# A change to a kernel

A Trainium2 kernel in Tile. Each change is traced through the code before it is run; then its result is given, and at the end why.

## The inputs

From the reference program:

~~~python
D_MODEL = 1024
BATCH = 1
SEQ = 512
DEPTH = 2
N_MIXERS = 3
N_SSD_LAYERS = (DEPTH + 2) // N_MIXERS
N_S5_LAYERS = (DEPTH + 1) // N_MIXERS
N_DSA_LAYERS = DEPTH // N_MIXERS
NORM_EPS = 1e-6
FFN_DIM = 2816
SSD_INNER = 2 * D_MODEL
SSD_HEAD_DIM = 64
SSD_HEADS = SSD_INNER // SSD_HEAD_DIM
SSD_GROUPS = 8
SSD_HEADS_PER_GROUP = SSD_HEADS // SSD_GROUPS
SSD_STATE = 128
SSD_CONV = 4
SSD_CONV_DIM = SSD_INNER + 2 * SSD_GROUPS * SSD_STATE
SSD_PROJ = SSD_INNER + SSD_CONV_DIM + SSD_HEADS
SCAN_CHUNK_MAX = 256
S5_GROUP_WIDTH = 16
S5_GROUPS = D_MODEL // S5_GROUP_WIDTH
S5_STATE = 64
ATTN_HEADS = 16
ATTN_HEAD_DIM = D_MODEL // ATTN_HEADS
IDX_HEADS = 8
IDX_DIM = 64
TOPK_MAX = 256
QUERY_BLOCK = 128
ROPE_THETA = 10000.0
DSA_Q = ATTN_HEADS * ATTN_HEAD_DIM
DSA_PROJ = DSA_SPLITS[-1] + IDX_HEADS
kernel_name = "hybrid_ssd_s5_dsa_macaron"
~~~

The reference program's inputs, by name, type and shape:

~~~text
x: float32 [1, 512, 1024]
ffn1_norm: float32 [2, 1024]
ffn1_w_in: float32 [2, 1024, 5632]
ffn1_w_out: float32 [2, 2816, 1024]
mix_norm: float32 [2, 1024]
ffn2_norm: float32 [2, 1024]
ffn2_w_in: float32 [2, 1024, 5632]
ffn2_w_out: float32 [2, 2816, 1024]
ssd_in_proj: float32 [1, 1024, 6176]
ssd_conv_w: float32 [1, 4, 4096]
ssd_conv_b: float32 [1, 4096]
ssd_dt_bias: float32 [1, 32]
ssd_a_log: float32 [1, 32]
ssd_d: float32 [1, 32]
ssd_gate_norm: float32 [1, 2048]
ssd_out_proj: float32 [1, 2048, 1024]
s5_b_re: float32 [1, 64, 64, 16]
s5_b_im: float32 [1, 64, 64, 16]
s5_c_re: float32 [1, 64, 16, 64]
s5_c_im: float32 [1, 64, 16, 64]
s5_lam_re: float32 [1, 64, 64]
s5_lam_im: float32 [1, 64, 64]
s5_log_step: float32 [1, 64]
s5_d: float32 [1, 1024]
s5_glu_w: float32 [1, 1024, 2048]
s5_glu_b: float32 [1, 2048]
dsa_in_proj: float32 [0, 1024, 1736]
dsa_out_proj: float32 [0, 1024, 1024]
final_norm: float32 [1024]
~~~

## The kernel

This version passes the check below. Parts that the changes do not touch are left out, as marked.

~~~python
import math
from contextlib import ExitStack
import concourse.bass as bass
import concourse.tile as tile
from concourse import mybir
from concourse.masks import make_identity
from concourse._compat import with_exitstack
F32 = mybir.dt.float32
F32R = mybir.dt.float32r
I32 = mybir.dt.int32
AF = mybir.ActivationFunctionType
OP = mybir.AluOpType
AX = mybir.AxisListType
T = 512
D = 1024
KD = 8
FF = 2816
FT = 22
# ... lines 19 to 22 left out
MAN = {mybir.EngineType.PE}
STAGES = ["f1_0", "ssd", "f2_0", "f1_1", "s5", "f2_1"]
@with_exitstack
def trunk_kernel(ctx, tc, x, ffn1_norm, ffn1_w_in, ffn1_w_out, mix_norm, ffn2_norm, ffn2_w_in, ffn2_w_out,
# ... lines 27 to 30 left out
    V, S, G, PE = nc.vector, nc.scalar, nc.gpsimd, nc.tensor
    const = ctx.enter_context(tc.tile_pool(name="const", bufs=1))
    wpool = ctx.enter_context(tc.tile_pool(name="wpool", bufs=3))
    hpool = ctx.enter_context(tc.tile_pool(name="hpool", bufs=8))
    work = ctx.enter_context(tc.tile_pool(name="work", bufs=2))
    psum = ctx.enter_context(tc.tile_pool(name="psum", bufs=4, space=bass.MemoryType.PSUM))
    dram = ctx.enter_context(tc.tile_pool(name="dram", bufs=1, space=bass.MemoryType.DRAM))
    def mm_ps():
        return psum.tile([128, 512], F32, tag="mm", name="mm", bufs=4)
    def aux_ps():
        return psum.tile([128, 512], F32, tag="aux", name="aux", bufs=4)
    def paced(dst, src):
        tc.keep_in_program_order(nc.sync.dma_start(dst, src))
    def rows_ap(src, r0, n, w=128):
        return bass.AP(tensor=src.tensor, offset=src.offset + r0 * w, ap=[[w, n], [1, w]])
# ... lines 46 to 56 left out
    xT = [const.tile([128, T], F32, name=f"xT{d}") for d in range(KD)]
    pre_es, xin_es = ExitStack(), ExitStack()
    pre = pre_es.enter_context(tc.tile_pool(name="pre0", bufs=2))
    xin = xin_es.enter_context(tc.tile_pool(name="xin", bufs=1))
    xt4 = xin.tile([128, 4, D], F32, name="xt4")
    def x_in(j, eng):
        js = slice(j * 256, j * 256 + 256)
        tc.keep_in_program_order(eng.dma_start(xt4[:, :, js], x[0].rearrange("(t p) d -> p t d", p=128)[:, :, js]))
    vrow = [xin.tile([n, 128], F32, name=f"vrow{i}") for i, n in enumerate((104, 128, 18, 16))]
    cols = [const.tile([128, v.shape[0]], F32, name=f"cols{i}") for i, v in enumerate(vrow)]
    C = {"f1": (3, 0), "cw": (1, 0), "sd": (2, 0), "dtb": (2, 16), "al": (2, 17)}
    def cols_of(i):
        n = vrow[i].shape[0]
        p = aux_ps()
        PE.transpose(p[:, :n], vrow[i], ident[0:n, 0:n])
# ... lines 72 to 76 left out
    for nm, src, n in (("mix", mix_norm, 16), ("f2", ffn2_norm, 16), ("fin", final_norm, 8),
                       ("gn", ssd_gate_norm, 16), ("cb", ssd_conv_b, 32), ("gb", s5_glu_b, 16)):
        G.dma_start(vrow[0][r:r + n], rows_ap(src, 0, n))
        C[nm] = (0, r)
        r += n
    G.dma_start(vrow[1], rows_ap(ssd_conv_w, 0, 128))
    sdr = xin.tile([16, 2], F32, name="sdr")
    G.dma_start(sdr, rows_ap(ssd_d, 0, 16, 2))
    for i, src in enumerate((ssd_dt_bias, ssd_a_log)):
        G.dma_start(vrow[2][16 + i:17 + i].rearrange("a (q h) -> a q h", q=4),
                    bass.AP(tensor=src.tensor, offset=src.offset, ap=[[32, 1], [0, 4], [1, 32]]))
# ... lines 88 to 91 left out
    def col(nm, j=0, n=1):
        i, r0 = C[nm]
        return cols[i][:, r0 + j:r0 + j + n]
    def both(*fs):
        return lambda: [f() for f in fs]
    def newton_rsqrt(ps4, n, scale):
        v = work.tile([128, 16], F32, name="nw_v")[:, :n]
        hv = work.tile([128, 16], F32, name="nw_h")[:, :n]
        y = work.tile([128, 16], F32, name="nw_y")[:, :n]
        a = work.tile([128, 16], F32, name="nw_a")[:, :n]
        V.tensor_scalar(v, ps4, scale, EPS, op0=OP.mult, op1=OP.add)
        V.tensor_scalar(hv, v, -0.5, None, op0=OP.mult)
        V.tensor_scalar(a.bitcast(I32), v.bitcast(I32), 1, None, op0=OP.logical_shift_right)
        V.tensor_scalar(y.bitcast(I32), a.bitcast(I32), -1, 0x5f3759df, op0=OP.mult, op1=OP.add)
        for _ in range(3):
# ... lines 107 to 110 left out
    def compact_sum(accs, p=None, first=True, last=True):
        p = p or aux_ps()
        for i, acc in enumerate(accs):
            for c in range(4):
                for q in range(4):
                    PE.matmul(p[q * 32:(q + 1) * 32, c:c + 1], acc[:, c * 128 + q * 32:c * 128 + q * 32 + 32],
                              ones[:, 0:1], start=first and i == 0 and c == 0, stop=last and i == len(accs) - 1,
                              skip_group_check=True)
        return p
    def bcast_rows(y4):
        p = aux_ps()
        for c in range(4):
            PE.transpose(p[:, c * 128:(c + 1) * 128], y4[:, c:c + 1].to_broadcast([128, 128]), ident)
        return p
    class Prep:
        def __init__(self, kind, gain, sink=None):
            self.kind, self.gain, self.sink = kind, gain, sink
            self.H, self.L = [None] * KD, [None] * KD
            self.acc = None
            self.later = []
        def square(self, d):
            sq = work.tile([128, T], F32, name="sq")
            S.activation(sq, xT[d], AF.Square)
            if d == 0:
                self.acc = work.tile([128, T], F32, name="acc", bufs=1)
                V.tensor_copy(self.acc, sq)
            elif d < KD - 1:
                V.tensor_tensor(self.acc, self.acc, sq, op=OP.add)
            else:
                self.sq = sq
        def take(self, d):
            g = col(self.gain[0], self.gain[1] + d)
            if self.kind == "hilo":
                h = hpool.tile([128, T], F32R, name="hH")
                S.activation(h, xT[d], AF.Copy, scale=g)
                lo = hpool.tile([128, T], F32R, name="hL")
                V.scalar_tensor_tensor(lo, xT[d], g, h.bitcast(F32), op0=OP.mult, op1=OP.subtract)
                self.H[d], self.L[d] = h, lo
                self.square(d)
            else:
                self.square(d)
                self.later.append(self.sink(d, g))
        def sums(self):
            self.ps = compact_sum([self.acc, self.sq])
        def flush(self):
            while self.later:
                self.later.pop(0)()
# ... lines 158 to 164 stand in the diff
        i = (eng or nc.sync).dma_start(st, src.rearrange("(k p) c -> p k c", p=128))
        return st, i
    def load_w(src, kt, eng=None):
        return split_w(fetch_w(src, kt, eng)[0], kt)
    def split_w(st, kt):
        hi = wpool.tile([128, KD, 128], F32R, name="whi", bufs=3)[:, :kt]
        S.copy(hi, st)
        lo = wpool.tile([128, KD, 128], F32R, name="wlo", bufs=3)[:, :kt]
        V.tensor_tensor(lo, st, hi.bitcast(F32), op=OP.subtract)
        return hi, lo
    def proj(ps, w, H, L, first=True, last=True):
        hi, lo = w
        n = len(H)
        for k in range(n):
            PE.matmul(ps, hi[:, k], H[k], start=first and k == 0, stop=False)
            PE.matmul(ps, hi[:, k], L[k], start=False, stop=False)
            PE.matmul(ps, lo[:, k], H[k], start=False, stop=last and k == n - 1)
    def ffn(pr, w_in, w_out, nxt, fill=(), ready=(), done=(), pad=0):
        fill, ready, done = list(fill), list(ready), list(done)
        def pop():
            if fill:
                fill.pop(0)()
        with tc.tile_pool(name="ffn", bufs=2) as fp:
            if pad:
                fp.tile([128, pad // 4], F32, name="pad", bufs=1)
            for a, b in PARTS:
                AH, AL = [], []
                for f in range(a, b):
                    if done:
                        pg, pu = done.pop(0)
                    else:
                        pg, pu = mm_ps(), mm_ps()
                        wg = ready.pop(0) if ready else load_w(w_in[:, f * 128:(f + 1) * 128], KD)
                        proj(pg, wg, pr.H, pr.L)
                        if f == 0:
                            pr.sums()
                        wu = ready.pop(0) if ready else load_w(w_in[:, FF + f * 128:FF + (f + 1) * 128], KD)
                        proj(pu, wu, pr.H, pr.L)
                        if f == 0:
                            pr.finish()
                    gt = fp.tile([128, T], F32, name="gt")
                    V.tensor_tensor(gt, pg, pr.rbc, op=OP.mult)
                    S.activation(gt, gt, AF.Silu)
                    up = fp.tile([128, T], F32, name="up")
                    V.tensor_tensor(up, pu, pr.rbc, op=OP.mult)
                    V.tensor_tensor(up, up, gt, op=OP.mult)
                    ah = fp.tile([128, T], F32R, name="ah", bufs=8)
                    S.copy(ah, up)
                    al = fp.tile([128, T], F32R, name="al", bufs=8)
                    V.tensor_tensor(al, up, ah.bitcast(F32), op=OP.subtract)
                    AH.append(ah)
                    AL.append(al)
                    pop()
                for d in range(KD):
                    po = mm_ps()
                    proj(po, load_w(w_out[a * 128:b * 128, d * 128:(d + 1) * 128], b - a), AH, AL)
                    V.scalar_tensor_tensor(xT[d], po, 0.5, xT[d], op0=OP.mult, op1=OP.add)
                    if b == FT:
                        nxt.flush()
                        nxt.take(d)
                    pop()
            while fill:
                fill.pop(0)()
        nxt.flush()
# ... lines 229 to 234 stand in the diff
            sc = es.enter_context(tc.tile_pool(name="ssdc", bufs=1))
            sp = es.enter_context(tc.tile_pool(name="ssd", bufs=2))
            sp.tile([128, 24], F32, name="pad", bufs=1)
            def dec2():
                m = sp.tile([128, 2, T], F32, name="dec")
                return m[:, 0], m[:, 1]
            wd = wpool.tile([128, KD, 128], F32, name="wst", bufs=4)
            nc.sync.dma_start(wd[:, :, 0:32], w_in[:, 6144:6176].rearrange("(k p) c -> p k c", p=128))
            for q in range(1, 4):
                G.tensor_copy(wd[:, :, q * 32:(q + 1) * 32], wd[:, :, 0:32])
            pd = mm_ps()
            proj(pd, split_w(wd, KD), pr.H, pr.L)
            pr.sums()
            pf = mm_ps()
            proj(pf, load_w(w_in[:, 4096:4224], KD), pr.H, pr.L)
            pr.finish()
            v = sp.tile([128, T], F32, name="y")
            V.tensor_tensor(v, pd, pr.rbc, op=OP.mult)
            V.tensor_scalar(v, v, col("dtb"), None, op0=OP.add)
            ax, ex = dec2()
            V.scalar_tensor_tensor(ax, v, -1.0, v, op0=OP.mult, op1=OP.max)
            S.activation(ex, ax, AF.Exp, scale=-1.0)
            w1 = sp.tile([128, T], F32, name="cv")
            V.tensor_scalar(w1, ex, 1.0, None, op0=OP.add)
            ln = sp.tile([128, T], F32, name="y")
            S.activation(ln, w1, AF.Ln)
            rw, dt = dec2()
            S.activation(rw, ln, AF.Exp, scale=-1.0)
            V.scalar_tensor_tensor(w1, w1, -1.0, ex, op0=OP.add, op1=OP.subtract)
            V.tensor_tensor(w1, w1, rw, op=OP.mult)
            V.scalar_tensor_tensor(dt, v, 0.0, ln, op0=OP.max, op1=OP.add)
            V.tensor_tensor(dt, dt, w1, op=OP.subtract)
            acol = sc.tile([128, 1], F32, name="acol")
            S.activation(acol, col("al"), AF.Exp)
            V.tensor_scalar(acol, acol, -1.0, None, op0=OP.mult)
            dA = sp.tile([128, T], F32, name="y")
# ... lines 271 to 291 left out
            def cs_rows(dst, h, parts):
                n = dst.shape[-1]
                G.dma_start(dst, bass.AP(tensor=d_cs.tensor, offset=d_cs.offset + h * T + T - n,
                                         ap=[[0, parts]] + [[T, k] for k in dst.shape[1:-1]] + [[1, n]]))
# ... lines 296 to 299 left out
            def dt_tok():
                ptk = aux_ps()
                for c in range(4):
                    PE.transpose(ptk[:, c * 128:(c + 1) * 128], pack[:, c * 128:(c + 1) * 128], ident)
                V.tensor_copy(tok.rearrange("p a b -> p (a b)"), ptk)
                pds = aux_ps()
                PE.matmul(pds[:, :128], ones[0:32], dd.rearrange("p a b -> p (a b)"), start=True, stop=True)
                V.tensor_copy(decS.rearrange("p a b -> p (a b)"), pds[:, :128])
            def conv(ct):
                c0 = 2048 + ct * 128
                p = pf
                if ct != 16:
                    p = mm_ps()
                    proj(p, load_w(w_in[:, c0:c0 + 128], KD), pr.H, pr.L)
                raws.append(raws.pop(0))
                raw = raws[0]
                V.tensor_tensor(raw[:, 4:], p, pr.rbc, op=OP.mult)
                cv = sp.tile([128, T], F32, name="cv")
                S.activation(cv, raw[:, 1:T + 1], AF.Copy, scale=col("cw", ct))
                for j in range(1, 4):
                    V.scalar_tensor_tensor(cv, raw[:, 1 + j:T + 1 + j], col("cw", j * 32 + ct), cv, op0=OP.mult,
                                           op1=OP.add)
                return cv
            def silu(cv, ct, nm):
                o = sp.tile([128, T], F32, name=nm)
                S.activation(o, cv, AF.Silu, bias=col("cb", ct))
                return o
            raws = [sc.tile([128, T + 4], F32, name=f"raw{i}") for i in range(2)]
            for raw in raws:
# ... lines 329 to 331 left out
            def pop():
                if pend:
                    pend.pop(0)()
            def out_rows(a, b, last=False):
                for d in range(KD):
                    po = mm_ps()
                    proj(po, load_w(w_out[a * 128:b * 128, d * 128:(d + 1) * 128], b - a), YH[a:b], YL[a:b])
                    V.tensor_tensor(xT[d], po, xT[d], op=OP.add)
                    if last:
                        nxt.take(d)
                    pop()
            def gate(ct, nm):
                p = mm_ps()
                proj(p, load_w(w_in[:, ct * 128:(ct + 1) * 128], KD), pr.H, pr.L)
                z = sp.tile([128, T], F32, name="cv")
                V.tensor_tensor(z, p, pr.rbc, op=OP.mult)
                sz = sp.tile([128, T], F32, name=nm)
                S.activation(sz, z, AF.Silu)
                return sz
            def scan(g, BT, CT, XS, SZ):
                st = {}
                def head():
                    pcb = aux_ps()
                    for c in range(4):
                        s = slice(c * 128, (c + 1) * 128)
                        PE.matmul(pcb[:, s], BT[:, s], CT[:, s], start=True, stop=True)
                    st["cb"] = sp.tile([128, T], F32, name="cb", bufs=1)
                    S.copy(st["cb"], pcb)
                    dtx = sp.tile([128, 4, 256], F32, name="dtx", bufs=1)
                    wx = sp.tile([128, 3, 256], F32, name="wx", bufs=1)
                    for c2 in range(2):
                        px = aux_ps()
                        for c in range(2):
                            for e in range(2):
                                PE.transpose(px[:, c * 256 + e * 128:c * 256 + e * 128 + 128],
                                             XS[e][:, (2 * c2 + c) * 128:(2 * c2 + c + 1) * 128], ident)
                        pv = px.rearrange("p (c h k) -> p c h k", c=2, h=4)
                        for dst, o in ((wx, 64), (dtx, 0)):
                            n = min(2, dst.shape[1] - 2 * c2)
                            V.tensor_tensor(dst[:, 2 * c2:2 * c2 + n].rearrange("p c (h k) -> p c h k", h=4), pv[:, :n],
                                            tok[:, 2 * c2:2 * c2 + n, o + 4 * g:o + 4 * g + 4][:, :, :, None]
                                            .to_broadcast([128, n, 4, 64]), op=OP.mult)
                    pbt = aux_ps()
                    for c in range(3):
                        s = slice(c * 128, (c + 1) * 128)
                        PE.transpose(pbt[:, s], BT[:, s], ident)
# ... lines 378 to 422 left out
                def outp(e):
# ... lines 424 to 431 left out
                    for c in range(4):
                        for hh in range(2):
                            s = slice(c * 128, (c + 1) * 128)
                            k0 = (2 * e + hh) * 64
# ... lines 436 to 441 left out
                    sq = work.tile([128, T], F32, name="sq")
# ... lines 443 to 457 left out
                def sums():
                    with tc.high_priority(4000):
                        norm()
# ... lines 461 to 464 left out
            fin = []
            for g in range(NG):
                BT = silu(conv(16 + g), 16 + g, "BT")
                pop()
                CT = silu(conv(24 + g), 24 + g, "CT")
                pop()
                XS, SZ = [], []
# ... lines 472 to 480 left out
                head, pend, last = scan(g, BT, CT, XS, SZ)
# ... lines 482 to 485 left out
                fin = [last]
# ... lines 487 to 493 left out
    s5 = {}
    def s5_setup(pp, part):
        if part == 0:
            s5["H"] = dram.tile([128, 64, 128], F32, name="d_H")
            s5["P"] = dram.tile([128, 64, 256], F32, name="d_P")
            s5["t"] = [dram.tile([128, 2, 8, 64], F32, name=f"d_t{i}") for i in range(8)]
            s5["dT"] = const.tile([16, 64], F32, name="p_dT")
        d_H, d_P, d_t = s5["H"], s5["P"], s5["t"]
        st = {}
        def sm(nm, n=64):
# ... lines 504 to 525 left out
            G.dma_start(st["step"], bass.AP(tensor=s5_log_step.tensor, offset=s5_log_step.offset,
                                               ap=[[0, 128], [1, 64]]))
# ... lines 528 to 579 left out
        def lam():
            lr, li, step = st["lr"], st["li"], st["step"]
            expf(step, step)
            yield
            a, th, n, s, sh, c = sm("a"), sm("th"), sm("n"), sm("s"), sm("sh"), sm("c")
# ... lines 585 to 650 left out
            for nm, e in (("ER", ER), ("EI", EI)):
                st[nm] = pp.tile([128, 64, 8], F32, name="p_r" + nm, bufs=1)
# ... lines 653 to 657 left out
            s5["rho"] = const.tile([128, 64], F32, name="rho")
# ... lines 659 to 753 left out
        def save(names):
            for nm in names:
                s5[nm] = dram.tile(list(st[nm].shape), F32, name="d_" + nm)
# ... lines 757 to 780 left out
    def s5_sink(d, g):
        hp = s5["up"].tile([128, 8, 64], F32, name="s5u")
        S.activation(hp.rearrange("p q k -> p k q"), xT[d].rearrange("p (k q) -> p k q", q=8), AF.Copy, scale=g)
        if "u" not in s5:
            s5["u"] = [dram.tile([128, 8, 64], F32, name=f"d_u{i}") for i in range(KD)]
# ... lines 786 to 790 left out
    def in_ops(i):
        if i not in s5_in:
            sp = s5["op"]
            U = sp.tile([128, 8, 64], F32, name="U", bufs=4)
            H = sp.tile([128, 8, 128], F32, name="opH", bufs=2)
            nc.sync.dma_start(H, s5["H"][:, gs8(i)])
            nc.sync.dma_start(U, s5["u"][i].rearrange("(g c) q k -> (c q) g k", c=16))
            tb = sp.tile([128, 2, 8, 64], F32, name="tb", bufs=3)
            nc.sync.dma_start(tb, s5["t"][i])
            s5_in[i] = U, H, tb
        return s5_in[i]
    def out_ops(i, h):
        if (i, h) not in s5_out:
            P_ = s5["op"].tile([128, 4, 256], F32, name="opP", bufs=5)
            nc.sync.dma_start(P_, s5["P"][:, i * 8 + h * 4:i * 8 + h * 4 + 4])
# ... lines 806 to 809 left out
    def glu_cols(j):
        c0 = (j % 2) * D + (j // 2) * 128
        return s5_glu_w[0, :, c0:c0 + 128]
    def res_w(j):
        st = wpool.tile([128, KD, 128], F32, name="wst", bufs=4)
        nc.sync.dma_start(st, glu_cols(j).rearrange("(k p) c -> p k c", p=128))
        hi = [hpool.tile([128, 4, 128], F32R, tag="hH", name="hH") for _ in range(2)]
        lo = [hpool.tile([128, 4, 128], F32R, tag="hL", name="hL") for _ in range(2)]
        for i in range(2):
            S.copy(hi[i], st[:, 4 * i:4 * i + 4])
            V.tensor_tensor(lo[i], st[:, 4 * i:4 * i + 4], hi[i].bitcast(F32), op=OP.subtract)
        res[j] = (hi, lo)
    def s5_stage(pr, nxt):
        with ExitStack() as es:
            sp = es.enter_context(tc.tile_pool(name="s5", bufs=2))
            rm = s5["op"].tile([128, 4, 16], F32, name="rm", bufs=1)
            V.tensor_tensor(rm, kmask[:, None, :].to_broadcast([128, 4, 16]),
                            pr.y4[:, :, None].to_broadcast([128, 4, 16]), op=OP.mult)
            p = aux_ps()
            PE.matmul(p[:, 0:64], qsel, rm.rearrange("p a b -> p (a b)"), start=True, stop=True)
            rL = s5["op"].tile([128, 64], F32, name="rL", bufs=1)
            V.tensor_copy(rL, p[:, 0:64])
            GH, GL = [None] * KD, [None] * KD
            def scan(i):
                U, W, tb = in_ops(i)
                V.tensor_tensor(U, U, rL[:, None, :].to_broadcast([128, 8, 64]), op=OP.mult)
                rh = sp.tile([128, 8, 64], F32, name="rh", bufs=1)
                G.memset(rh[:, :, 0:1], 0.0)
                G.tensor_copy(rh[:, :, 1:], s5["rho"][:, gs8(i)][:, :, None].to_broadcast([128, 8, 63]))
                pb = aux_ps()
                for g in range(8):
                    s = slice(g * 64, g * 64 + 64)
                    for hf in range(2):
                        m = slice(hf * 64, hf * 64 + 64)
                        PE.matmul(pb[m, s], W[:, g, m], U[:, g], start=True, stop=True)
                z1 = sp.tile([128, T], F32, name="z1", bufs=1)
                z2 = sp.tile([128, 8, 64], F32, name="z2")
                S.copy(fl(z2)[0:64], pb[64:128])
                S.copy(fl(z2)[64:128], pb[0:64])
# ... lines 849 to 855 left out
                G.memset(v1[:, :, 0:1], 0.0)
                S.copy(v2[0:64, :, 1:64], z[64:128, :, 0:63])
                S.copy(v2[64:128, :, 1:64], z[0:64, :, 0:63])
                V.tensor_tensor(v1[:, :, 1:64], z[:, :, 0:63], tb[:, 0, :, 0:63], op=OP.mult)
                V.tensor_tensor(v2[:, :, 1:64], v2[:, :, 1:64], tb[:, 1, :, 0:63], op=OP.mult)
                V.tensor_tensor(v1[:, :, 1:64], v1[:, :, 1:64], v2[:, :, 1:64], op=OP.subtract)
                return U, v1
            def mix(i, ins, gy):
                for h in range(2):
                    py = aux_ps()
                    for w, first in ((128, True), (0, False)):
                        for g in range(4):
                            for e in range(2):
                                PE.matmul(py[e * 64:e * 64 + 64, g * 128:g * 128 + 128], ins[e][0 if first else 1][:, h * 4 + g],
                                          out_ops(i + e, h)[:, g, w:w + 128], start=first and g == 0,
                                          stop=not first and g == 3, skip_group_check=True)
                    S.activation(gy[:, :, h * 4:h * 4 + 4].rearrange("p q g c -> p g q c"),
                                 py.rearrange("p (g q c) -> p g q c", g=4, q=8), AF.Gelu_apprx_tanh)
            def channels(i, gy):
# ... lines 875 to 877 left out
                for h in range(2):
                    pt = aux_ps()
                    for q in range(4):
                        PE.transpose(pt[:, q * 128:q * 128 + 128], gy[:, h * 4 + q].rearrange("p g c -> p (g c)"), ident)
                    pv = pt.rearrange("p (q e k) -> p q e k", q=4, e=2)
                    for e in range(2):
                        gh, gl = [t_[i + e][:, h * 256:h * 256 + 256].rearrange("p (q k) -> p q k", q=4) for t_ in (GH, GL)]
                        S.copy(gh, pv[:, :, e])
                        V.tensor_tensor(gl, pv[:, :, e], gh.bitcast(F32), op=OP.subtract)
            rps = [mm_ps() for _ in range(2 * NR)]
            def glu_k(i):
                for j in range(2 * NR):
                    hi, lo = res[j]
                    proj(rps[j], (hi[i // 4][:, i % 4:i % 4 + 1], lo[i // 4][:, i % 4:i % 4 + 1]), GH[i:i + 1],
                         GL[i:i + 1], first=i == 0, last=i == KD - 1)
            def glu_out(d, pv, pg):
                sg = sp.tile([128, T], F32, tag="z2", name="sg")
                S.activation(sg, pg, AF.Sigmoid, bias=col("gb", 8 + d))
                V.scalar_tensor_tensor(sg, pv, col("gb", d), sg, op0=OP.add, op1=OP.mult)
                xv = xT[d].rearrange("p (k q) -> p q k", q=8)
                V.tensor_tensor(xv, xv, sg.rearrange("p (q k) -> p q k", q=8), op=OP.add)
                nxt.take(d)
            ins = {}
            for i in range(0, KD + 2, 2):
                if i < KD:
                    ins[i] = scan(i), scan(i + 1)
                if i:
                    gy = sp.tile([128, 8, 8, 16], F32, name="gy", bufs=1)
                    mix(i - 2, ins[i - 2], gy)
                if i >= 4:
                    glu_k(i - 4)
                    glu_k(i - 3)
                if i:
                    channels(i - 2, gy)
            p0, w0 = aux_ps(), load_w(glu_cols(2 * NR), KD, eng=G)
            n0 = KD - 2
            proj(p0, [w_[:, :n0] for w_ in w0], GH[:n0], GL[:n0], last=False)
            for i in (KD - 2, KD - 1):
                glu_k(i)
            proj(p0, [w_[:, n0:] for w_ in w0], GH[n0:], GL[n0:], first=False)
            for d in range(NR):
                glu_out(d, rps[2 * d], rps[2 * d + 1])
            for d in range(NR, KD):
                pp = []
                for j in (2 * d, 2 * d + 1):
                    if j == 2 * NR:
                        pp.append(p0)
                        continue
                    pp.append(aux_ps() if d in (2, 3) else mm_ps())
                    proj(pp[-1], load_w(glu_cols(j), KD, eng=G), GH, GL)
                glu_out(d, *pp)
    fin = {}
    def fin_sink(d, g):
        if "o" not in fin:
            fin["o"] = fin["p"].tile([128, 4, D], F32, name="fo", bufs=1)
        xg = fin["p"].tile([128, T], F32, name="xg")
        S.activation(xg, xT[d], AF.Copy, scale=g)
        def rows():
            p = aux_ps()
            for t in range(4):
                PE.transpose(p[:, t * 128:(t + 1) * 128], xg[:, t * 128:(t + 1) * 128], ident)
            V.tensor_copy(fin["o"][:, :, d * 128:(d + 1) * 128], p.rearrange("p (t c) -> p t c", t=4))
        return rows
# ... lines 941 to 947 stand in the diff
        if st == "s5":
            s5["op"] = op_es.enter_context(tc.tile_pool(name="s5op", bufs=2))
            s5["up"] = up_es.enter_context(tc.tile_pool(name="s5u", bufs=2))
            return Prep("s5", ("mix", 8), s5_sink)
        L = int(st[-1])
        return Prep("hilo", (st[:2], 8 * L))
    stages = list(STAGES)
    stages.append(None)
    prep = prep_for(stages[0])
    pre0 = s5_setup(pre, 0)
    wq = []
    def first_w(j, eng):
        c0 = (j % 2) * FF + (j // 2) * 128
        st_, ins = fetch_w(ffn1_w_in[0][:, c0:c0 + 128], KD, eng)
        tc.keep_in_program_order(ins)
        wq.append(st_)
    first_w(0, nc.sync)
    x_in(1, nc.sync)
    first_w(1, nc.sync)
    x_in(2, nc.sync)
    x_in(3, nc.sync)
    first_w(2, nc.sync)
    first_w(3, nc.sync)
    done = [(mm_ps(), mm_ps()) for _ in range(2)]
    with tc.manual_schedule(engines={mybir.EngineType.Activation, mybir.EngineType.DVE, mybir.EngineType.PE}):
        xps, w = {}, {}
        def turn(d):
            xps[d] = aux_ps()
            for t in range(4):
                PE.transpose(xps[d][:, t * 128:(t + 1) * 128], xt4[:, t, d * 128:(d + 1) * 128], ident)
        def split_x(d):
            p, g = xps[d], col(prep.gain[0], prep.gain[1] + d)
            prep.H[d] = hpool.tile([128, T], F32R, name="hH")
            S.activation(prep.H[d], p, AF.Copy, scale=g)
            prep.L[d] = hpool.tile([128, T], F32R, name="hL")
            V.scalar_tensor_tensor(prep.L[d], p, g, prep.H[d].bitcast(F32), op0=OP.mult, op1=OP.subtract)
        def part(i, j, k, n=1):
            proj(done[i][j], [w_[:, k:k + n] for w_ in w[2 * i + j]], prep.H[k:k + n], prep.L[k:k + n], first=k == 0,
                 last=k + n == KD)
        S.activation(warm, ones[:, 0:1], AF.Copy, scale=ones[:, 0:1])
        cols_of(3)
        def keep_x(d):
            if d % 2:
                S.copy(xT[d], xps[d])
            else:
                V.tensor_copy(xT[d], xps[d])
# ... lines 994 to 999 left out
        w[0] = split_w(wq[0], KD)
# ... lines 1001 to 1005 left out
        part(0, 0, 0, 2)
        w[1] = split_w(wq[1], KD)
        part(0, 0, 2, 2)
# ... lines 1009 to 1011 left out
        part(0, 1, 0, 4)
# ... lines 1013 to 1015 left out
        w[2] = split_w(wq[2], KD)
        part(0, 0, 4, 2)
        part(0, 1, 4, 2)
        part(0, 0, 6, 2)
        for d in range(KD - 1):
            prep.square(d)
        w[3] = split_w(wq[3], KD)
        part(0, 1, 6, 2)
        part(1, 0, 0, KD)
        prep.square(KD - 1)
        prep.sums()
        part(1, 1, 0, 4)
        prep.finish()
        part(1, 1, 4, 4)
        first_w(4, nc.sync)
        ready = [split_w(wq[4], KD)]
        late_cols()
    xin_es.close()
    ffns = [s for s in stages[:-1] if s[0] == "f"]
    s5_pre = []
    if "s5" in stages:
        before = [s for s in stages[:stages.index("s5")] if s[0] == "f"]
        s5_pre = before[-3:-1]
    for i, s in enumerate(stages[:-1]):
        pr, prep = prep, prep_for(stages[i + 1])
        nxt = prep
        if s == "ssd":
            with tc.manual_schedule(engines=MAN):
                ssd(pr, nxt)
        elif s == "s5":
            with tc.manual_schedule(engines=MAN):
                s5_stage(pr, nxt)
            op_es.close()
        else:
            L = int(s[-1])
            wi, wo = (ffn1_w_in, ffn1_w_out) if s[:2] == "f1" else (ffn2_w_in, ffn2_w_out)
            if s in s5_pre[:1]:
                ffn(pr, wi[L], wo[L], nxt, fill=pre0, ready=ready, done=done, pad=224)
                pre_es.close()
            elif s in s5_pre:
                with tc.tile_pool(name="pre1", bufs=2) as pp:
                    ffn(pr, wi[L], wo[L], nxt, fill=s5_setup(pp, 1))
            elif stages[i + 1] == "s5":
                fill = [lambda: None] * 46
                for j in range(2):
                    for h in range(2):
                        fill[24 + 4 * h + 2 * j] = lambda j=j, h=h: out_ops(j, h)
                for j in range(2):
                    fill[40 + 2 * j] = lambda j=j: in_ops(j)
                fill[44] = lambda: out_ops(2, 0)
                for j in range(2 * NR):
                    fill[39 + 2 * j] = lambda j=j: res_w(j)
# ... lines 1068 to 1074 stand in the diff
        else:
            S.activation(fin["o"][:, t], fin["o"][:, t], AF.Copy, scale=prep.y4[:, t:t + 1])
        (nc.sync, nc.scalar)[t % 2].dma_start(out[0, t * 128:(t + 1) * 128, :], fin["o"][:, t])
_INS = ["x", "ffn1_norm", "ffn1_w_in", "ffn1_w_out", "mix_norm", "ffn2_norm", "ffn2_w_in", "ffn2_w_out",
        "ssd_in_proj", "ssd_conv_w", "ssd_conv_b", "ssd_dt_bias", "ssd_a_log", "ssd_d", "ssd_gate_norm",
        "ssd_out_proj", "s5_b_re", "s5_b_im", "s5_c_re", "s5_c_im", "s5_lam_re", "s5_lam_im", "s5_log_step", "s5_d",
        "s5_glu_w", "s5_glu_b", "final_norm"]
_OUTS = [((1, 512, 1024), "float32")]
def kernel(**inputs):
    import numpy as _np
    import concourse.bacc as _bacc
    import concourse.tile as _tile
    from concourse import mybir as _mybir
    from concourse.bass_utils import run_bass_kernel_spmd as _run
    nc = _bacc.Bacc("TRN2", target_bir_lowering=False, num_devices=1)
    arrays, args = {}, []
    for name in _INS:
        a = _np.ascontiguousarray(inputs[name])
        arrays[f"in_{name}_dram"] = a
        args.append(nc.dram_tensor(f"in_{name}_dram", a.shape, _mybir.dt.from_np(a.dtype), kind="ExternalInput").ap())
    for i, (shape, dtype) in enumerate(_OUTS):
        dt = _mybir.dt.from_np(_np.dtype(dtype))
        args.append(nc.dram_tensor(f"out_{i}_dram", shape, dt, kind="ExternalOutput").ap())
    with _tile.TileContext(nc, schedule_with_timeline_sim=True) as tc:
        trunk_kernel(tc, *args)
    r = _run(nc, [arrays], core_ids=[0])
    return r.results[0]["out_0_dram"]
~~~

## The check

Each version is built for the chip and then run in the instruction-level simulator with its race detector on. The run must end, and the outputs must be finite and agree with the reference within bounds. A version can fail by a data race, a semaphore race, a deadlock, NaN or inf, wrong values, a read of memory that it has not written, or a refusal by the build. The simulator fills memory that was never written with NaN and refuses most reads of bytes that still belong to an earlier tile. Tile gives a tile its slot at its first write; tiles of one tag take their slots in the order in which the code first writes them, while other ready work may be reordered; a deadlock over slots is found when the kernel is built. The race detector takes semaphore waits and drains, with what follows from them, as order. Queue order serves between TensorE's matmuls and transposes, except in the row-tile case below; on another engine it does not order a compute instruction's write after an earlier compute instruction's read, whatever the distance. It also counts as data races, when nothing orders them, two engines on one PSUM bank and 32-partition quadrant, reads included; two matmuls from different row tiles of one tiling mode into one bank and quadrant; and two Pool instructions in which different Q7 cores both read or both write the same 16 partitions, the cores being counted from each operand's start partition. A wait on an engine's compute instruction covers its earlier compute instructions. Most reads of SBUF or PSUM bytes last written under another tensor's name are refused, padding included.

## Change 1, to the kernel above

~~~diff
--- before.py
+++ after.py
@@ -158,7 +158,7 @@
         def finish(self):
             self.y4 = newton_rsqrt(self.ps[:, 0:4], 4, 1.0 / D)
             if self.kind == "hilo":
-                self.rbc = work.tile([128, T], F32, name="rbc")
+                self.rbc = work.tile([128, T], F32, name="rbc", bufs=1)
                 S.copy(self.rbc, bcast_rows(self.y4))
     def fetch_w(src, kt, eng=None):
         st = wpool.tile([128, KD, 128], F32, name="wst", bufs=4)[:, :kt]
@@ -229,6 +229,289 @@
         if nxt.kind != "hilo":
             nxt.sums()
             nxt.finish()
+    def accumulate(dst, src):
+        G.dma_start(dst, src, accum_op=OP.add)
+    ALL = {mybir.EngineType.PE, mybir.EngineType.Activation, mybir.EngineType.DVE, mybir.EngineType.Pool,
+           mybir.EngineType.SP}
+    def ffn7(pr, w_in, w_out, nxt, parts, fill=(), late=None):
+        fill = list(fill)
+        c0, c1 = slice(0, 256), slice(256, 512)
+        items, at = [], {}
+        def add(key, src, kt):
+            at[key] = len(items)
+            items.append((src, kt))
+        for p, (a, b) in enumerate(parts):
+            for f in range(a, b):
+                add(("g", f), w_in[:, f * 128:(f + 1) * 128], KD)
+                if p == 0:
+                    add(("u", f), w_in[:, FF + f * 128:FF + (f + 1) * 128], KD)
+            for d in range(KD):
+                add((p, d), w_out[a * 128:b * 128, d * 128:(d + 1) * 128], b - a)
+        raws, whole = [], {}
+        def fetch_to(j):
+            while len(raws) < min(j + 1, len(items)):
+                raws.append(fetch_w(*items[len(raws)])[0])
+        def split(j):
+            if j < len(items) and j not in whole:
+                fetch_to(j)
+                whole[j] = split_w(raws[j], items[j][1])
+        sevens = list(range(parts[0][1], FT))
+        es = ExitStack()
+        fp = es.enter_context(tc.tile_pool(name="ffn7", bufs=max(b - a for a, b in parts)))
+        es7 = ExitStack()
+        sv = es7.enter_context(tc.tile_pool(name="seven", bufs=2, side="right"))
+        TH, TL = [None] * 4, [None] * 4
+        def pop():
+            if fill:
+                fill.pop(0)()
+        def build(k):
+            st = {}
+            g0, g1 = col(pr.gain[0], pr.gain[1] + k), col(pr.gain[0], pr.gain[1] + k + 4)
+            def parts_of_u():
+                t = st["t"] = sv.tile([128, 7, 256], F32, tag="ut", name="t7", bufs=1)
+                u1 = st["u1"] = work.tile([128, T], F32, name="sq")[:, :256]
+                V.scalar_tensor_tensor(t[:, 4], xT[k][:, c0], g0, pr.rbc[:, c0], op0=OP.mult, op1=OP.mult)
+                V.scalar_tensor_tensor(u1, xT[k][:, c1], g0, pr.rbc[:, c1], op0=OP.mult, op1=OP.mult)
+            def parts_of_v():
+                t = st["t"]
+                V.scalar_tensor_tensor(t[:, 5:7].rearrange("p j c -> p (j c)"), xT[k + 4], g1, pr.rbc, op0=OP.mult,
+                                       op1=OP.mult)
+                V.tensor_tensor(t[:, 1], t[:, 4], st["u1"], op=OP.subtract)
+            def sums():
+                t = st["t"]
+                V.tensor_tensor(t[:, 3], t[:, 6], st["u1"], op=OP.subtract)
+                V.scalar_tensor_tensor(t[:, 2], t[:, 1], -1.0, t[:, 6], op0=OP.mult, op1=OP.subtract)
+                V.scalar_tensor_tensor(t[:, 0], t[:, 2], -1.0, t[:, 5], op0=OP.mult, op1=OP.subtract)
+            def halves(j0, j1):
+                if TH[k] is None:
+                    TH[k] = sv.tile([128, 7, 256], F32R, name="th", bufs=4)
+                    TL[k] = sv.tile([128, 7, 256], F32R, name="tl", bufs=4)
+                S.copy(TH[k][:, j0:j1], st["t"][:, j0:j1])
+                V.tensor_tensor(TL[k][:, j0:j1], st["t"][:, j0:j1], TH[k][:, j0:j1].bitcast(F32), op=OP.subtract)
+            return [parts_of_u, parts_of_v, sums, lambda: halves(3, 7), lambda: halves(0, 3)]
+        def mul(ps, w, j, first=False):
+            hi, lo = w
+            for k in range(4):
+                mh, ml = TH[k][:, j], TL[k][:, j]
+                PE.matmul(ps[:, c0], hi[:, k], mh, start=first and k == 0, stop=False, skip_group_check=True)
+                PE.matmul(ps[:, c0], hi[:, k], ml, start=False, stop=False, skip_group_check=True)
+                PE.matmul(ps[:, c0], lo[:, k], mh, start=False, stop=k == 3, skip_group_check=True)
+        def gated(up, sign, gt, out):
+            AH, AL = out
+            V.scalar_tensor_tensor(up, up, sign, gt, op0=OP.mult, op1=OP.mult)
+            ah = fp.tile([128, T], F32R, name="ah")
+            S.copy(ah, up)
+            al = fp.tile([128, T], F32R, name="al")
+            V.tensor_tensor(al, up, ah.bitcast(F32), op=OP.subtract)
+            AH.append(ah)
+            AL.append(al)
+        pairs = {}
+        class Pair:
+            def __init__(self, f):
+                self.f, self.W = f, {}
+                j = FF + f * 128
+                self.u = sv.tile([128, KD, 128], F32, tag="ut", name="wu", bufs=3)
+                nc.sync.dma_start(self.u, w_in[:, j:j + 128].rearrange("(k p) c -> p k c", p=128))
+            def four(self, j, src, pool=None):
+                hi = hpool.tile([128, 4, 128], F32R, tag="hH", name="hH") if pool is None else \
+                    pool.tile([128, 4, 128], F32R, name="mh")
+                S.copy(hi, src)
+                lo = hpool.tile([128, 4, 128], F32R, tag="hL", name="hL") if pool is None else \
+                    pool.tile([128, 4, 128], F32R, name="ml")
+                V.tensor_tensor(lo, src, hi.bitcast(F32), op=OP.subtract)
+                self.W[j] = hi, lo
+            def five(self):
+                self.x5 = aux_ps().rearrange("p (k c) -> p k c", k=4)
+                V.tensor_tensor(self.x5, self.u[:, 0:4], self.u[:, 4:8], op=OP.add)
+            def add7(self):
+                fetch_to(at["g", self.f])
+                self.g = raws[at["g", self.f]]
+                accumulate(self.u[:, 0:4], self.g[:, 0:4])
+            def six(self):
+                V.tensor_tensor(self.u[:, 4:8], self.x5, self.g[:, 0:4], op=OP.add)
+            def add3(self):
+                accumulate(self.u[:, 4:8], self.g[:, 4:8])
+            def s5(self):
+                self.four(5, self.x5)
+            def s4(self):
+                self.four(4, self.u[:, 4:8], sv)
+            def s6(self):
+                self.four(6, self.u[:, 4:8])
+            def s7(self):
+                self.four(7, self.u[:, 0:4])
+            def s3(self):
+                self.four(3, self.u[:, 4:8])
+            def s12(self):
+                j = at["g", self.f]
+                split(j)
+                h, lo = whole[j]
+                self.W[1], self.W[2] = (h[:, 0:4], lo[:, 0:4]), (h[:, 4:8], lo[:, 4:8])
+            def acc_u4(self):
+                S.copy(self.up[:, c1], self.A[:, c0])
+            def c22(self):
+                V.tensor_tensor(self.up[:, c1], self.up[:, c1], self.E[:, c0], op=OP.add)
+            def silu0(self):
+                S.activation(self.gt[:, c0], self.gt[:, c0], AF.Silu)
+            def silu1(self):
+                S.activation(self.gt[:, c1], self.A[:, c0], AF.Silu)
+            def c21(self):
+                V.tensor_tensor(self.up[:, c0], self.up[:, c0], self.E[:, c0], op=OP.add)
+        def new_pair():
+            if len(pairs) < len(sevens):
+                f = sevens[len(pairs)]
+                pairs[f] = Pair(f)
+        def iteration(i, prev, more, out):
+            P = pairs[i]
+            N = pairs.get(i + 1) if more else None
+            P.gt, P.up = sv.tile([128, T], F32, name="gt"), sv.tile([128, T], F32, name="up")
+            j = at["g", i]
+            new_pair()
+            fetch_to(j + 3)
+            P.A, P.B = mm_ps(), mm_ps()
+            mul(P.A, P.W[1], 6 - 2, first=True)
+            if prev:
+                prev.acc_u4()
+            if N:
+                N.five()
+                N.add7()
+            if prev:
+                prev.c22()
+            split(j + 1)
+            if N:
+                N.s12()
+                N.s5()
+            S.copy(P.gt[:, c0], P.A[:, c0])
+            if prev:
+                mul(prev.A, prev.W[3], 6)
+            if N:
+                N.s4()
+                N.six()
+            if prev:
+                prev.silu0()
+                prev.silu1()
+            P.s3()
+            mul(P.B, P.W[2], 5, first=True)
+            V.tensor_tensor(P.gt[:, c0], P.gt[:, c0], P.B[:, c0], op=OP.add)
+            if prev:
+                mul(prev.E, prev.W[4], 0)
+                prev.c21()
+            mul(P.A, P.W[6], 2)
+            if N:
+                N.s6()
+                N.add3()
+            S.copy(P.up[:, c0], P.A[:, c0])
+            if prev:
+                gated(prev.up, -1.0, prev.gt, out)
+            P.E = aux_ps()
+            mul(P.E, P.W[7], 3, first=True)
+            if N:
+                N.s7()
+            else:
+                split(j + 2)
+            mul(P.A, P.W[5], 1)
+            pop()
+        fetch_to(2)
+        split(0)
+        split(1)
+        with tc.manual_schedule(engines=ALL):
+            todo = []
+            for p, (a, b) in enumerate(parts):
+                out = AH, AL = [], []
+                prev = None
+                for f in range(a, b):
+                    if p:
+                        iteration(f, prev, f + 1 < b, out)
+                        prev = pairs[f]
+                        continue
+                    pg, pu = mm_ps(), mm_ps()
+                    proj(pg, whole[2 * f], pr.H, pr.L)
+                    split(2 * f + 2)
+                    fetch_to(2 * f + 5)
+                    gt, up = sv.tile([128, T], F32, name="gt"), sv.tile([128, T], F32, name="up")
+                    if f == 0:
+                        pr.sums()
+                    else:
+                        for _ in range(2):
+                            todo and todo.pop(0)()
+                        V.tensor_tensor(gt, pg, pr.rbc, op=OP.mult)
+                        S.activation(gt, gt, AF.Silu)
+                    proj(pu, whole[2 * f + 1], pr.H, pr.L)
+                    split(2 * f + 3)
+                    fetch_to(2 * f + 6)
+                    if f == 0:
+                        pr.finish()
+                        V.tensor_tensor(gt, pg, pr.rbc, op=OP.mult)
+                        S.activation(gt, gt, AF.Silu)
+                        for k in range(4):
+                            todo += build(k)
+                    else:
+                        for _ in range(2):
+                            todo and todo.pop(0)()
+                    V.tensor_tensor(up, pu, pr.rbc, op=OP.mult)
+                    gated(up, 1.0, gt, out)
+                    pop()
+                n = b - a
+                last = b == FT
+                pos = []
+                steps = {}
+                if not last:
+                    def step(name):
+                        return lambda: getattr(pairs[b], name)()
+                    new_pair()
+                    if p == 0:
+                        new_pair()
+                    steps = {0: ["five"], 1: ["s5"], 2: ["s4"], 3: ["add7", "six"], 4: ["s6", "add3"], 6: ["s7"],
+                             7: ["s12"]}
+                def part(d, k0, k1):
+                    h, lo = whole[at[p, d]]
+                    proj(pos[d], (h[:, k0:k1], lo[:, k0:k1]), AH[k0:k1], AL[k0:k1], first=k0 == 0, last=k1 == n)
+                for d in range(KD):
+                    j = at[p, d]
+                    pos.append(mm_ps())
+                    outs = [d]
+                    if prev and d == 0:
+                        part(0, 0, n - 1)
+                        prev.acc_u4()
+                        prev.c22()
+                        mul(prev.A, prev.W[3], 6)
+                        prev.silu0()
+                        prev.silu1()
+                        mul(prev.E, prev.W[4], 0)
+                        prev.c21()
+                        gated(prev.up, -1.0, prev.gt, out)
+                        if last:
+                            es7.close()
+                            if late:
+                                late()
+                        outs = []
+                    elif prev and d == 1:
+                        part(1, 0, n - 1)
+                        part(0, n - 1, n)
+                        part(1, n - 1, n)
+                        outs = [0, 1]
+                    else:
+                        part(d, 0, n)
+                    if d < KD - 1 or last:
+                        split(j + 2)
+                    fetch_to(j + 5)
+                    for nm in steps.get(d, ()):
+                        getattr(pairs[b], nm)()
+                    todo and todo.pop(0)()
+                    for e in outs:
+                        V.scalar_tensor_tensor(xT[e], pos[e], 0.5, xT[e], op0=OP.mult, op1=OP.add)
+                        if last:
+                            nxt.flush()
+                            nxt.take(e)
+                        pop()
+                while not last and todo:
+                    todo.pop(0)()
+            while fill:
+                fill.pop(0)()
+            nxt.flush()
+            if nxt.kind != "hilo":
+                nxt.sums()
+                nxt.finish()
+        es.close()
     def ssd(pr, nxt):
         w_in, w_out = ssd_in_proj[0], ssd_out_proj[0]
         with ExitStack() as es:
@@ -941,7 +1224,6 @@
     op_es, up_es = ExitStack(), ExitStack()
     def prep_for(st):
         if st is None:
-            fin["p"] = ctx.enter_context(tc.tile_pool(name="fin", bufs=2))
             return Prep("final", ("fin", 0), fin_sink)
         if st == "ssd":
             return Prep("hilo", ("mix", 0))
@@ -1068,7 +1350,10 @@
                 ffn(pr, wi[L], wo[L], nxt, fill=fill)
                 up_es.close()
             else:
-                ffn(pr, wi[L], wo[L], nxt)
+                def late():
+                    fin["p"] = ctx.enter_context(tc.tile_pool(name="fin", bufs=2, side="right"))
+                with tc.manual_schedule(engines=MAN):
+                    ffn7(pr, wi[L], wo[L], nxt, ((0, 5), (5, 11), (11, 17), (17, 22)), late=late)
     for t in range(4):
         if t % 2:
             V.tensor_scalar(fin["o"][:, t], fin["o"][:, t], prep.y4[:, t:t + 1], None, op0=OP.mult)
~~~

### Trace

**Step 1. The hunks.**
- `rbc`: `work` tag `rbc` goes from 2 slots to 1.
- `ffn7` is added. It has pools `ffn7` (6 slots per tag) and `seven` (side right; tags `ut`, `th`, `tl`, `mh`, `ml`, `gt`, `up`). It reuses `wst` (4), `whi`/`wlo` (3), `hH`/`hL` (8), `sq`, and PSUM `mm` and `aux`. It adds Pool accumulate DMAs, and its schedule is manual on all five engines.
- `prep_for(None)` no longer opens pool `fin`.
- The last branch calls `ffn7` with parts (0,5),(5,11),(11,17),(17,22), and `late` opens `fin`.

**Step 2. Who calls it, and `rbc`.** `s5_pre` is [f1_0, f2_0], and f1_1 precedes s5, so only f2_1 reaches `ffn7`. Each `hilo` stage's `finish` writes `rbc` after the previous stage's last read in program order, so one slot costs a wait and makes no cycle.

**Step 3. Is the algebra right?** Let gate weights be A11, A12 and up weights A21, A22. `t` holds t4=B11, t5=B21, t6=B22, t1=B11-B12, t3=B22-B12, t2=B12-B11-B22 and t0=B11-B12+B22-B21. The weights are W5=A21+A22, W7=A21+A11, W6=W5+A11 and W3=W6+A12; W4=A22 is split by `s4` before `six` overwrites it.
- With A21 and A22 negated this is the seven-product scheme. `A` = A11·B11 + W6·t2 is U2, and adding W5·t1 gives U4.
- `up[c1]` = U4 + W7·t3, read before W4 joins `E`. `up[c0]` = U2 + `E` with W4·t0.
- The gate halves are A11·B11 + A12·B21 and U4 + W3·B22. The sign is undone by `gated(..., -1.0, ...)`.

The values hold.

**Step 4. PSUM groups and operands.** `mul(P.A, ..., first=True)` opens the bank; later `mul` calls on `A` have no start flag and touch only columns c0, so they add. `B` and `E` each open once. Reads between the matmuls are tile-tracked. `five` writes fp32 to PSUM from two SBUF inputs, and `six` reads one PSUM and one SBUF input. Both are legal. The accumulate DMAs go from the Pool queue, where the Trainium skill (DMA page) puts accumulation, and touch SBUF only.

**Step 5. Does the remaining `todo` read an updated `xT`?** `build` gives 4×5=20 closures. f=1..4 pop four each, 16 in all, leaving `parts_of_v`, `sums` and two `halves` of k=3. The first runs at d=0 and reads `xT[7]`, which changes only at d=7. That closes it.

**Step 6. Rotation of `whi`, `hH`, `ah`.** At d=0 after a seven phase, `part(0, 0, n - 1)` keeps whole[p,0] live, with [p,1] and the new [p,2]: three, which fits. `split` of [p,3] follows `part(0, n - 1, n)`. `hH` takes four per pair (s5, s3, s6, s7), so eight slots cover two pairs. `ah` has six slots and at most six live tiles; new ones come after the down projection has read the old. No fault here.

**Step 7. Space.** Bytes per partition: `xT` 16384, `wst` 16384, `whi`+`wlo` 24576, `hH`+`hL` 32768, `acc`+`sq`+`rbc` 8192, `ah`+`al` 24576, `th`+`tl` 57344, `mh`+`ml` 8192, `gt`+`up` 8192. That is 196608 without `ut`. `ut` is declared as `bufs=1` at 7168 and `bufs=3` at 4096. As max(7168, 12288) it gives 208896 plus small constants, just under about 212,800. As 3×7168 it gives 218112, over 208 KiB. How differing `bufs` of one tag combine is not settled by the printed lines, so a space refusal stays possible.

**Step 8. How many `wu` tiles are alive?** `new_pair` makes one pair per call while fewer than 17 exist.
- p=0 down: `new_pair()` twice gives 5, 6.
- Iterations 5..10 give 7..12.
- p=1 down: `if not last: ... new_pair()` gives 13. Live are 11, 12, 13; wu13 takes the place of wu10, whose last use `s3` ran in iteration 10.
- Iteration 11 makes 14 at its start. wu11 is still needed by `P.s3()` later in that iteration, so the DMA of wu14 waits for it. Up to `P.s3()` the iteration needs g12, already fetched (d=7 of p=1 ran `fetch_to(j+5)`, up to g15), and wu12. No cycle yet.
- Iterations 12..16 give 15..19, each one waiting the same way.
- p=2 down: `new_pair()` makes pair 20. 17, 18 and 19 are all live. With three slots, wu20 needs wu17's, and wu17 is last read by `self.four(3, self.u[:, 4:8])` in `iteration(17)`.

**Step 9. Can the SP queue afford that wait?** `Pair.__init__` issues `nc.sync.dma_start(self.u, ...)`, and `fetch_w` also defaults to `nc.sync`; `ALL` includes SP, so its order is the code's order. Before this `new_pair`, the deepest fetch was iteration 16's `fetch_to(j + 3)`. With j = at[g,16], that reaches (2,0), (2,1), (2,2). Item (2,3) is fetched first at d=0 by `fetch_to(j + 5)`, behind wu20's DMA.
- d=0: `split(j + 2)` is (2,2), present.
- d=1: `split(j + 2)` is (2,3). Its `S.copy(hi, st)` waits for a DMA standing behind wu20.
- wu20 waits for `s3` of pair 17, an `S.copy` and a Vector subtract that stand after this split on in-order ACT and DVE.

The cycle is: ACT split of (2,3) → SP fetch → SP wu20 → ACT `s3(17)` → ACT split of (2,3). Nothing breaks it.

**Step 10. Would another reading of `ut` avoid it?** With one slot, wu5 waits for `t7` of k=3, read by `halves` at d=2 and d=3, while `five` on DVE at d=0 waits for wu5. That is a cycle too. If `t7` merely overlaps the first `wu` bytes, the same early wait arises. Only four or more `wu` slots would avoid step 9, and `bufs=3` does not give them.

**Step 11. Pool nesting.** `es7.close()` precedes `late()`, both on the right side, and `fin["p"]` exists before the first `nxt.take`. This is in order.

**Step 12. Weighing.** The arithmetic and the PSUM use stand. The fault met on every schedule is the fourth live `wu` tile at the third part's down projection, with the SP queue stuck ahead of the fetch of item (2,3). A space refusal through `ut` is possible but depends on a sizing rule not visible here. The forecast is a deadlock over slots, found when the kernel is built.

Verdict before the run: it deadlocks (chance of passing: 8 in 100).

### Result

The version was refused by the build.

~~~text
AssertionError: In a pool, same tags must have the same bufs, align_bytes and offset, but bufs 3 != 1 or align_bytes 32 != 32 or offset None != None for ut
  line 1356, in trunk_kernel: ffn7(pr, wi[L], wo[L], nxt, ((0, 5), (5, 11), (11, 17), (17, 22)), late=late)
  line 460, in ffn7: new_pair()
  line 362, in new_pair: pairs[f] = Pair(f)
  line 313, in __init__: self.u = sv.tile([128, KD, 128], F32, tag="ut", name="wu", bufs=3)
~~~

## Trying a fix

The message compares `bufs` for tag `ut`: 3 comes from `Pair.__init__`, 1 from the earlier `t7` tile in `build`; alignment and offset agree. Step 7 saw both numbers but left the rule open. Both lines came with the change. The tiles must agree without three slots of 7168 bytes, so `t7` has to become pieces of at most 4096: rows 3 to 6 and rows 0 to 2, exactly the two `halves` calls. With three slots, `wu5` and `wu6` must also not both be written before the last piece of k=3, because four closures of `todo` are left there. Step 9's cycle must go too: the unconditional `new_pair()` at p=1 raises the lead from i+2 to i+3, making four live pairs before part 2's down projection. Calling it only at p=0 keeps three.

~~~diff
--- before.py
+++ after.py
@@ -269,24 +269,26 @@
             g0, g1 = col(pr.gain[0], pr.gain[1] + k), col(pr.gain[0], pr.gain[1] + k + 4)
             def parts_of_u():
-                t = st["t"] = sv.tile([128, 7, 256], F32, tag="ut", name="t7", bufs=1)
+                t = st["t"] = sv.tile([128, 4, 256], F32, tag="ut", name="t7", bufs=3)
                 u1 = st["u1"] = work.tile([128, T], F32, name="sq")[:, :256]
-                V.scalar_tensor_tensor(t[:, 4], xT[k][:, c0], g0, pr.rbc[:, c0], op0=OP.mult, op1=OP.mult)
+                V.scalar_tensor_tensor(t[:, 1], xT[k][:, c0], g0, pr.rbc[:, c0], op0=OP.mult, op1=OP.mult)
                 V.scalar_tensor_tensor(u1, xT[k][:, c1], g0, pr.rbc[:, c1], op0=OP.mult, op1=OP.mult)
             def parts_of_v():
                 t = st["t"]
-                V.scalar_tensor_tensor(t[:, 5:7].rearrange("p j c -> p (j c)"), xT[k + 4], g1, pr.rbc, op0=OP.mult,
+                V.scalar_tensor_tensor(t[:, 2:4].rearrange("p j c -> p (j c)"), xT[k + 4], g1, pr.rbc, op0=OP.mult,
                                        op1=OP.mult)
-                V.tensor_tensor(t[:, 1], t[:, 4], st["u1"], op=OP.subtract)
+                b3 = st["b3"] = sv.tile([128, 3, 256], F32, tag="ut", name="t3", bufs=3)
+                V.tensor_tensor(b3[:, 1], t[:, 1], st["u1"], op=OP.subtract)
             def sums():
-                t = st["t"]
-                V.tensor_tensor(t[:, 3], t[:, 6], st["u1"], op=OP.subtract)
-                V.scalar_tensor_tensor(t[:, 2], t[:, 1], -1.0, t[:, 6], op0=OP.mult, op1=OP.subtract)
-                V.scalar_tensor_tensor(t[:, 0], t[:, 2], -1.0, t[:, 5], op0=OP.mult, op1=OP.subtract)
+                t, b3 = st["t"], st["b3"]
+                V.tensor_tensor(t[:, 0], t[:, 3], st["u1"], op=OP.subtract)
+                V.scalar_tensor_tensor(b3[:, 2], b3[:, 1], -1.0, t[:, 3], op0=OP.mult, op1=OP.subtract)
+                V.scalar_tensor_tensor(b3[:, 0], b3[:, 2], -1.0, t[:, 2], op0=OP.mult, op1=OP.subtract)
             def halves(j0, j1):
+                src = st["t"] if j0 else st["b3"]
                 if TH[k] is None:
                     TH[k] = sv.tile([128, 7, 256], F32R, name="th", bufs=4)
                     TL[k] = sv.tile([128, 7, 256], F32R, name="tl", bufs=4)
-                S.copy(TH[k][:, j0:j1], st["t"][:, j0:j1])
-                V.tensor_tensor(TL[k][:, j0:j1], st["t"][:, j0:j1], TH[k][:, j0:j1].bitcast(F32), op=OP.subtract)
+                S.copy(TH[k][:, j0:j1], src)
+                V.tensor_tensor(TL[k][:, j0:j1], src, TH[k][:, j0:j1].bitcast(F32), op=OP.subtract)
             return [parts_of_u, parts_of_v, sums, lambda: halves(3, 7), lambda: halves(0, 3)]
         def mul(ps, w, j, first=False):
@@ -456,8 +458,8 @@
                 steps = {}
                 if not last:
-                    def step(name):
-                        return lambda: getattr(pairs[b], name)()
-                    new_pair()
+                    while todo:
+                        todo.pop(0)()
                     if p == 0:
+                        new_pair()
                         new_pair()
                     steps = {0: ["five"], 1: ["s5"], 2: ["s4"], 3: ["add7", "six"], 4: ["s6", "add3"], 6: ["s7"],
~~~

Every `ut` tile now asks for three slots of at most 4096 bytes, 12288 in all, and the seven combinations keep their values. Draining `todo` releases both pieces of k=3 before the pairs need them. Iteration i makes pair i+2, so three are live and `wu(i+2)` waits only for `s3` of i-1. Space stays near 208896 plus constants, close to about 212,800. That margin and a first simulation of the accumulates and the two `mh` slots are the risks. Chance of passing: 62 in 100.

The patched version passed the check.

The run confirms the patched version as a whole: three slots of at most 4096 bytes build, fit and give right values; it was not run on a chip. It cures the fault. Draining `todo` gives up interleaving k=3's last four closures with the first down projection, and pairs from 13 on are made later; pairs 7 to 12 are made where they were. The early drain and the `new_pair()` move were not tested alone, so the need for each rests on the count.

## Why change 1 failed

The message gives the deciding rule: in one pool, `tile` calls with equal tags must ask for equal `bufs`, whatever the sizes of their tiles. Before the change no pool had a tag `ut`, and the printed calls that share a tag agree: each `wst` asks for `bufs=4`, and `hH`, like `z2` with `sg`, takes its pool's default.

On a chip. The build refuses this version, so no program exists and nothing reaches a chip.

The trace in hindsight. Step 7 saw the two slot counts on one tag, then asked how they "combine" and kept the refusal only as a space question. It assumed that the builder merges them. Step 10 went on to reason about one slot or an overlap, layouts that no build of this version produces.

Steps 8 and 9 take three slots as given. Their count holds: pair 20 is made while 17, 18 and 19 live, and the SP queue would stand before the fetch of item (2,3). That deadlock is likely but was not run, since the build stops far earlier, at the first part's `new_pair()`. Step 12's "met on every schedule" is therefore false. Step 10's "Only four or more `wu` slots would avoid step 9" holds only for this change's order of calls: the patched version has three slots and passes, with `new_pair()` before a down projection only when `p == 0`.

To carry over. When several `tile` calls in one pool have the same `tag`, given or taken from the name, compare their `bufs`, `align_bytes` and `offset` before reasoning about slot rotation or space; a mismatch is refused at the first `tile` call that disagrees with the earlier ones.
